# Two-layer transformer trunk: gated delta rule, indexed attention, convolutional feed-forward, gated embeddings

A Trainium2 kernel in Tile, and a series of changes to it. Each change is traced through the code, then its result is given.

Weights are streamed by DMA, split into a high and a low F32R part by ScalarE and VectorE, and multiplied on TensorE into `mm` PSUM tiles by the generators `gemm_t_steps` and `gemm_steps`. The gated delta layer runs eight head groups; for each it computes keys, queries, values and a gate, inverts small triangular blocks on GpSimd, and solves and reads out on TensorE through `sp` and `bk` tiles. The work of one group is held in the generator `self.inter` and stepped between the matmuls of the next group, so that the small matmuls fill gaps. Data dependences and slot releases order the engines; `behind` adds compile-time edges that place the small matmuls after a chosen large one. At the last group the output projection is started early by `ahead`, with `self.loose` selecting `self.tail` instead of `self.recent`.

## The inputs

The reference program's inputs, by name, type and shape:

~~~text
x: float32 [1, 256, 2048]
p: float32 [2, 1, 256, 256]
gdn_w_in: float32 [1, 2048, 12352]
gdn_conv_w: float32 [1, 4, 8192]
gdn_a_log: float32 [1, 32]
gdn_dt_bias: float32 [1, 32]
gdn_norm_g: float32 [1, 128]
gdn_w_o: float32 [1, 4096, 2048]
dsa_w_in: float32 [1, 2048, 5264]
dsa_kidx_ln_g: float32 [1, 128]
dsa_kidx_ln_b: float32 [1, 128]
dsa_w_o: float32 [1, 2048, 2048]
rel_bias: float32 [32, 16]
ln1_g: float32 [2, 2048]
ln1_b: float32 [2, 2048]
ffn_w_gate: float32 [2, 2048, 5120]
ffn_w_up: float32 [2, 2048, 5120]
ffn_conv_w: float32 [2, 3, 5120]
ffn_w_down: float32 [2, 5120, 2048]
ln2_g: float32 [2, 2048]
ln2_b: float32 [2, 2048]
ple_w_proj: float32 [2, 256, 2048]
ple_w_gate: float32 [2, 2048, 2048]
~~~

## The kernel

This version passes the check below. Parts that the changes do not touch are left out, as marked.

~~~python
import itertools
import math
from contextlib import ExitStack
import numpy as np
import concourse.bass as bass
from concourse import mybir
F32 = mybir.dt.float32
F32R = mybir.dt.float32r
I32 = mybir.dt.int32
AF = mybir.ActivationFunctionType
ALU = mybir.AluOpType
PSUM = bass.MemoryType.PSUM
DRAM = bass.MemoryType.DRAM
P = 128
S = 256
D = 2048
KT = D // P
D_FF = 5120
ALPHA = 4.0 ** 0.25
LN_EPS = 1e-5
RMS_EPS = 1e-6
BIG = 3.0e38
SENT = -3.4e38
NR = 383
W_AHEAD = 1000
C_IDENT, C_TRI, C_QMIN, C_XINIT, C_ONES, C_REP, C_BLK, C_CMIN, C_CAUSAL = 0, 128, 256, 384, 640, 768, 896, 900, 1028
N_CONST = 1156
def constants():
# ... lines 29 to 47 left out
    return c, (np.arange(32)[:, None] == b[None, :]).astype(np.float32)
def bcast(ap, n, axis):
    dims = [list(x) for x in ap.ap]
    dims.insert(axis, [0, n])
    return bass.AP(tensor=ap.tensor, offset=ap.offset, ap=dims)
class Trunk:
    def __init__(self, nc, tc, ctx, t):
        self.low_last = False
        self.nc, self.tc, self.t = nc, tc, t
        pool = lambda **k: ctx.enter_context(tc.tile_pool(**k))
# ... lines 58 to 66 left out
        self.ident = self.const.tile([P, P], F32, tag="ident", name="ident")
        cst = self.cst = self.cp.tile([P, C_CMIN - P], F32, tag="cst", name="cst")
        self.tri = cst[:, C_TRI - P:C_TRI - P + P]
        self.xinit = cst[:, C_XINIT - P:C_XINIT - P + 256]
        self.ones = cst[:, C_ONES - P:C_ONES - P + P]
        self.rep = cst[:, C_REP - P:C_REP - P + P]
        self.blk = cst[:, C_BLK - P:C_BLK - P + 4]
        self.qmin = cst[:, C_QMIN - P:C_QMIN - P + P]
        self.xT = self.xtp.tile([P, KT, 2, S], F32R, tag="xT", name="xT")
        self.loose = False
        self.first, self.ready, self.inter = (), {}, iter(())
    def after(self, ins, to, sync=False):
        kind = mybir.DependencyClass.Sync if sync else mybir.DependencyClass.NoSync
        self.tc.add_manual_dep(ins.ins, to.ins.name, mybir.DependencyInfo(kind, mybir.DependencyReason.DATA),
                               reason="order")
    def behind(self, ins):
        self.after(ins, self.tail if self.loose else self.recent)
        return ins
    def weights(self, src, rows, nk, *cols, own=None):
        key = (src.tensor.name, src.offset, rows, cols)
        if key in self.ready:
            return self.ready.pop(key)
        nc = self.nc
        shape = [P, nk, sum(n for _, n in cols)]
        raw = self.wp.tile(shape, F32, tag="raw", name="raw")
        o = 0
        for c0, n in cols:
            nc.sync.dma_start(out=raw[:, :, o:o + n],
                              in_=src[rows:rows + nk * P, c0:c0 + n].rearrange("(k p) n -> p k n", p=P))
            o += n
        hi, lo = own or (self.hl.tile(shape, F32R, tag=k, name=k) for k in ("hi", "lo"))
        with self.tc.high_priority(offset=W_AHEAD):
            act = nc.scalar.activation(hi, raw, AF.Copy)
            ins = nc.vector.tensor_tensor(lo, raw, hi.bitcast(F32), op=ALU.subtract)
        if self.first:
            for y, to in zip((act, ins), self.first):
                self.after(y, to)
            self.first = ()
        self.split_by = act, ins
        return hi, lo
    def early(self, *args, own=None):
        src, rows, nk, *cols = args
        self.ready[src.tensor.name, src.offset, rows, tuple(cols)] = self.weights(*args, own=own)
    def gemm_t_steps(self, src, c0, n, x, done, kt=KT):
        nc = self.nc
        for c in range(c0, c0 + n, 256):
            w = min(256, c0 + n - c)
            nt = [(o, min(P, w - o)) for o in range(0, w, P)]
            ps = [self.mm.tile([P, 512], F32, tag="mm", name="mm_ps") for _ in nt]
# ... lines 116 to 140 left out
    def gemm_steps(self, src, c0, n, x, kt, done, also=(), end=1, held=None, pin=False):
        nc = self.nc
        cols = ((c0, n), *also)
        n = sum(m for _, m in cols)
        ps = [self.mm.tile([P, 512], F32, tag="mm", name="b_ps") for _ in range(2)]
        nk = min(1 << (1024 // n).bit_length() - 1, kt)
        starts = list(range(0, kt, nk))
        for group in [[k0] for k0 in starts[:-end]] + [starts[-end:]]:
            last = group[-1] == starts[-1]
            parts = []
            for k0 in group:
                m = min(nk, kt - k0)
                hi, lo = self.weights(src, k0 * P, m, *cols)
                parts += [(k0 + k, hi[:, k, :], lo[:, k, :]) for k in range(m)]
            if last and held is not None:
                held()
            behind = self.last if last and (pin or held is not None) else None
            for halves in ((0,), (1,)) if last else (range(2),):
                for k, hi, lo in parts:
                    for a in halves:
                        xh, xl = (x(k)[:, j, a * P:(a + 1) * P] for j in range(2))
                        ins = nc.tensor.matmul(ps[a][:, :n], xh, hi, start=k == 0, stop=False)
                        if behind is not None:
                            self.after(ins, behind)
                        self.before = self.recent = nc.tensor.matmul(ps[a][:, :n], xl, hi, start=False, stop=False)
                    next(self.inter, None)
                for k, hi, lo in parts:
                    for a in halves:
                        self.last = self.recent = nc.tensor.matmul(ps[a][:, :n], x(k)[:, 0, a * P:(a + 1) * P], lo,
                                                                   start=False, stop=k == kt - 1)
                next(self.inter, None)
                if last:
                    done(a, ps[a][:, :n])
            yield
    def parted(self, pool, name, n):
        a = self.big.tile([P, 32, 2, S], F32R, tag="big", name=name + "A")
        b = pool.tile([P, n - 32, 2, S], F32R, tag=name + "B", name=name + "B") if n > 32 else None
        return lambda k: a[:, k] if k < 32 else b[:, k - 32]
    @staticmethod
    def go_(*steps):
        steps = list(steps)
        while steps:
            steps = [g for g in steps if next(g, steps) is not steps]
    def gemm_t(self, *args):
        self.go_(self.gemm_t_steps(*args))
    def gemm(self, *args, **how):
        self.go_(self.gemm_steps(*args, **how))
    def fold(self, pool, out, ps):
        nc = self.nc
        m = ps.shape[0]
        t = pool.tile([P, S], F32, tag="fold", name="fold", bufs=2)
        nc.scalar.activation(t[:m], ps[:, S:], AF.Copy)
        nc.vector.tensor_tensor(out, ps[:, :S], t[:m], op=ALU.add)
    def split(self, hi, lo, src):
        return (self.nc.scalar.activation(hi, src, AF.Copy),
                self.nc.vector.tensor_tensor(lo, src, hi.bitcast(F32), op=ALU.subtract))
    def to_xT(self, xT, x, a, k0, to=None):
        ps = self.sp.tile([P, 4, P], F32, tag="sp", name="t_ps")
# ... lines 199 to 203 left out
    def rows(self, pool, src, n, tag, bufs=1, start=None):
        r = pool.tile([P, n], F32, tag=tag, name=tag, bufs=bufs)
        ins = self.nc.gpsimd.dma_start(out=r, in_=bass.AP(tensor=src.tensor, offset=src.offset, ap=[[0, P], [1, n]]))
        if start is not None:
            self.after(ins, start, sync=True)
        return r
    def residual(self, xb, ps, st):
        self.nc.vector.scalar_tensor_tensor(xb, xb, ALPHA, ps, op0=ALU.mult, op1=ALU.add)
        self.nc.vector.bn_stats(st, xb)
    def moments(self, pool, st, eps):
        nc = self.nc
        mv = pool.tile([P, 2], F32, tag="mv", name="mv", bufs=4)
# ... lines 216 to 218 left out
    def rsqrt(self, pool, z, n):
        nc = self.nc
        y = pool.tile([P, n], F32, tag=f"rs{n}", name=f"rs{n}", bufs=4)
        t = pool.tile([P, n], F32, tag=f"rt{n}", name=f"rt{n}", bufs=2)
        yi = y.bitcast(I32)
        nc.vector.tensor_scalar(yi, z.bitcast(I32), 1, None, op0=ALU.logical_shift_right)
        nc.vector.tensor_scalar(yi, yi, -1.0, 1597463007.0, op0=ALU.mult, op1=ALU.add)
        nc.vector.tensor_scalar(z, z, -0.5, None, op0=ALU.mult)
        for _ in range(3):
            nc.vector.tensor_tensor(t, y, y, op=ALU.mult)
            nc.vector.tensor_tensor(t, t, z, op=ALU.mult)
            nc.vector.scalar_tensor_tensor(y, t, 1.5, y, op0=ALU.add, op1=ALU.mult)
        return y
    def scale_of(self, pool, st, a):
        nc = self.nc
        mv = pool.tile([P, 2], F32, tag="lmv", name="lmv", bufs=2)
        w = pool.tile([P, 4], F32, tag="lw", name="lw", bufs=2)
# ... lines 236 to 247 left out
    def layer_norm(self, pool, g, b, gb, copies):
        nc, x, xT = self.nc, self.x, self.xT
        (_, r0, nm0), (m1, r1, _) = self.scales
        with self.tc.high_priority():
# ... lines 252 to 255 left out
            for k0 in range(0, KT, 2):
# ... lines 257 to 263 left out
                ps = self.sp.tile([P, 2, S], F32, tag="bk" if k0 % 4 else "sp", name="n_ps")
# ... lines 265 to 269 left out
                xb = pool.tile([P, 2, S], F32, tag="xb", name="xb", bufs=2)
# ... lines 271 to 290 left out
            def apply(halves=range(2)):
                for a in halves:
                    nc.vector.tensor_tensor(x[:, a, cs], x[:, a, cs], gr, op=ALU.mult)
                    nc.vector.tensor_tensor(x[:, a, cs], x[:, a, cs], br, op=ALU.add)
            return apply
        return affine
    def gdn_gates(self, pool, w, gk):
        nc, t = self.nc, self.t
        ab, dt, al, gr = w[:64, 0:S], w[:, 256:288], w[:, 288:320], w[:64, 320:448]
        def done(n, ps):
            with self.tc.high_priority():
                self.fold(pool, ab, ps)
# ... lines 303 to 305 left out
        ps = self.sp.tile([P, 2, 64], F32, tag="sp", name="ab_ps")
# ... lines 307 to 324 left out
        self.beta = gk.tile([P, 2, 32], F32, tag="beta", name="beta")
# ... lines 326 to 328 left out
        self.gc = gk.tile([P, 2, 32], F32, tag="gc", name="gc")
        self.ngc = gk.tile([P, 2, 32], F32, tag="ngc", name="ngc")
        self.gout = gk.tile([P, 32], F32, tag="go", name="go")
        g64 = g.rearrange("p a h -> p (a h)")
        pc = self.sp.tile([P, 256], F32, tag="sp", name="gc_ps")
# ... lines 334 to 340 left out
        self.grow = self.dr.tile([64, P], F32, tag="grow", name="grow", bufs=1)
        nc.gpsimd.dma_start(out=self.grow, in_=gr)
    def gdn(self, ahead):
        nc, tc, t = self.nc, self.tc, self.t
        oT = self.oT = self.big.tile([P, 32, 2, S], F32R, tag="big", name="oT")
        with tc.tile_pool(name="gk", bufs=1) as gk, tc.tile_pool(name="gw", bufs=1) as pool:
            cw = gk.tile([P, 4, 64], F32, tag="cw", name="cw")
            ng = gk.tile([P, 1], F32, tag="ng", name="ng")
            xs = [pool.tile([P, 4, S], F32, tag=k, name="x_in", bufs=2 if k == "qd" else 1)
                  for k in ("qd", "qd", "zs", "u")]
            w = pool.tile([P, 1024], F32, tag="L", name="gates")
            def load(nb):
                k0 = 4 * nb
                if not nb:
                    src, shape = t["gdn_w_in"], [P, 4, 256]
                    raw = self.wp.tile(shape, F32, tag="raw", name="raw")
                    tiles = [self.hl.tile(shape, F32R, tag=k, name=k) for k in ("hi", "lo")]
# ... lines 358 to 379 left out
    def gdn_groups(self, pool, gk, cw, ng, oT, load, gates, ahead):
        nc, t = self.nc, self.t
        w_in = t["gdn_w_in"]
        pm = pool.tile([P, 2, 4, P], F32, tag="pm", name="pm")
        nc.gpsimd.memset(pm, 0.0)
        LB = pool.tile([P, 2, 6, P], F32, tag="LB", name="LB")
        nc.gpsimd.memset(LB, 0.0)
        pair = lambda c, b: (0, 3, 5)[c] + b - c - 1
        pads = [pool.tile([P, 3 + S], F32, tag=f"pd{i}", name=f"pd{i}") for i in range(2)]
# ... lines 389 to 393 left out
        def conv(n0, out):
            def done(n, ps):
                pd = pads[n % 2]
                self.fold(pool, pd[:, 3:], ps)
                ac = pool.tile([P, S], F32, tag="ac", name="ac", bufs=2)
                w = cw[:, :, n0 + n]
                nc.scalar.activation(ac, pd[:, 3:], AF.Identity, scale=w[:, 3:4])
                for k in (2, 1, 0):
                    nc.vector.scalar_tensor_tensor(ac, pd[:, k:k + S], w[:, k:k + 1], ac, op0=ALU.mult, op1=ALU.add)
                o = out(n)
                block = lambda a: ac[:, a * P:(a + 1) * P].rearrange("p (b i) -> p b i", b=4)
                for o, c in zip(o, (block(0), block(1))) if isinstance(o, list) else ((o, ac),):
                    nc.scalar.activation(o, c, AF.Tanh, scale=0.5)
                    nc.vector.scalar_tensor_tensor(o, o, 1.0, c, op0=ALU.add, op1=ALU.mult)
            return done
        def decays(s):
            g = s["g"]
            dm = s["qd"] = pool.tile([P, 2, 4, P], F32, tag="qd", name="qd", bufs=2)
            nc.sync.dma_start(out=dm, in_=bass.AP(tensor=self.grow.tensor, offset=self.grow.offset + 4 * g * P,
                                                    ap=[[0, P], [32 * P, 2], [1, 4 * P]]))
            L = s["L"] = pool.tile([P, 4, 2, P], F32, tag="L", name="L")
            for a in range(2):
                for h in h4:
                    ins = nc.scalar.activation(L[:, h, a], dm[:, a, h], AF.Relu,
                                               bias=self.ngc[:, a, 4 * g + h:4 * g + h + 1])
                    if g:
                        self.behind(ins)
                nc.scalar.activation(L[:, :, a], L[:, :, a], AF.Exp, scale=-1.0)
        def causal(s):
            g, dm = s["g"], s["qd"]
            do = s["qo"] = pool.tile([P, 4, P], F32, tag="qo", name="qo", bufs=2)
            for h in h4:
                nc.scalar.activation(do[:, h], dm[:, 1, h], AF.Exp, bias=self.gout[:, 4 * g + h:4 * g + h + 1])
            n21 = s["n21"] = pool.tile([P, 4, P], F32, tag="n21", name="n21", bufs=2)
            nc.vector.tensor_tensor(five(n21), bcast(s["gram"][0][:, :, P:S], 2, 2), five(do), op=ALU.mult)
            for a in range(2):
                for h in h4:
                    gc = self.gc[:, a, 4 * g + h:4 * g + h + 1]
                    nc.vector.scalar_tensor_tensor(dm[:, a, h], dm[:, a, h], gc, self.qmin, op0=ALU.subtract, op1=ALU.min)
                nc.scalar.activation(dm[:, a], dm[:, a], AF.Exp)
            gt = s["gt"] = pool.tile([P, 2, 4, P], F32, tag="gt", name="gt")
            for a, ps in enumerate(s["gram"]):
                nc.vector.tensor_tensor(five(gt[:, a]), bcast(ps[:, :, 0:P], 2, 2), five(dm[:, a]), op=ALU.mult)
            lo = s["lo"] = self.dr.tile([32, 2, 4, 6, 32], F32, tag="lb", name="lo")
            for c in range(3):
                nc.sync.dma_start(out=lo.rearrange("k a h n j -> k (a h) (n j)")[:, :, 32 * pair(c, c + 1):][:, :, :96 - 32 * c],
                                  in_=gt[32 * c:32 * c + 32, :, :, 32 * c + 32:].rearrange("k a h i -> k (a h) i"))
            sq = s["sq"] = pool.tile([P, 2, S], F32, tag="y0", name="sq")
            nc.scalar.activation(sq, s["q"], AF.Square)
            xm = s["xm"] = pool.tile([P, 4, 16], F32, tag="xm", name="xm")
            nc.vector.tensor_tensor(xm, bcast(s["x8"].rearrange("p q e -> p (q e)"), 4, 1), bcast(self.blk, 16, 2),
                                    op=ALU.mult)
        def keys(g, rest=()):
            s = {"g": g}
            def out(x):
                def tile(n):
                    if not n:
                        s[x] = pool.tile([P, 2, S], F32, tag=x, name=x)
                    return s[x][:, n]
                return tile
            steps = (self.gemm_t_steps(w_in, 2048 + 256 * g, 256, self.xT, conv(16 + 2 * g, out("k"))),
                     self.gemm_t_steps(w_in, 256 * g, 256, self.xT, conv(2 * g, out("q"))))
            if not g:
                for nb in range(4):
                    load(nb)
                    if nb:
                        next(steps[1])
                    self.first = self.halves
                    next(steps[0])
                next(steps[1])
                next(gates)
            for i, x in enumerate(steps):
                for j, _ in enumerate(x):
                    if i and rest:
                        rest.pop(0)()
            return s
        def gram(k, y, pin=True):
            p1 = self.sp.tile([P, 2, S], F32, tag="sp", name="g1_ps")
            p2 = self.sp.tile([P, 2, P], F32, tag="sp", name="g2_ps")
            for j in range(2):
                for ins in (nc.tensor.matmul(p1[:, j], k[:, j, 0:P], y[:, j], start=True, stop=True),
                            nc.tensor.matmul(p2[:, j], k[:, j, P:S], y[:, j, P:S], start=True, stop=True)):
                    if pin:
                        self.behind(ins)
            return p1, p2
        def sums(s):
            g = s["g"]
            small = lambda tag, *shape: pool.tile([P, *shape], F32, tag=tag, name=tag, bufs=2)
            ss, ik = small("ss", 4), small("ik", 4)
            s["gram"] = gram(s["k"], s["k"], g > 0)
            for a, ps in enumerate(s["gram"]):
                for h in range(2):
                    d = pool.tile([P, P], F32, tag="sqs", name="dg")
                    nc.vector.scalar_tensor_tensor(d, ps[:, h, 0:P], 1.0, self.ident, op0=ALU.mult, op1=ALU.mult,
                                                   accum_out=ss[:, 2 * h + a:2 * h + a + 1])
            c, x8 = s["c"], s["x8"] = small("c", 2, 2, 2), small("x8", 2, 8)
            nc.vector.tensor_scalar(ss, ss, 4 * RMS_EPS, None, op0=ALU.add)
            rk = self.rsqrt(pool, ss, 4)
            nc.vector.tensor_tensor(ik, rk, rk, op=ALU.mult)
            jar = lambda ap: bcast(ap.rearrange("p (j a) -> p a j", a=2), 2, 3)
            beta = self.beta[:, :, 4 * g:4 * g + 4].rearrange("p a (j r) -> p a j r", r=2)
            nc.vector.tensor_tensor(c, beta, jar(ik), op=ALU.mult)
            flat = lambda ap: ap.rearrange("p a j r -> p (a j r)")
            nc.vector.tensor_scalar(x8[:, 1], flat(c), -1.0, None, op0=ALU.mult)
            sv = x8[:, 0].rearrange("p (a j r) -> p a j r", a=2, j=2)
            nc.vector.tensor_tensor(sv, beta, jar(rk), op=ALU.mult)
            nc.vector.tensor_scalar(x8[:, 0], x8[:, 0], 0.5, None, op0=ALU.mult)
            rd = s["rd"] = self.dr.tile([2, P], F32, tag="rd", name="rd")
            nc.sync.dma_start(out=rd.rearrange("j p -> p j"), in_=rk.rearrange("p (j a) -> p a j", a=2)[:, 1])
        def blocks(s):
            g, c, L = (s[x] for x in ("g", "c", "L"))
            p1, p2 = s["gram"]
            for a, ps in enumerate((p1, p2)):
                for h in h4:
                    nc.vector.scalar_tensor_tensor(L[:, h, a], ps[:, h // 2, 0:P], c[:, a, h // 2, h % 2:h % 2 + 1],
                                                   L[:, h, a], op0=ALU.mult, op1=ALU.mult)
            lt = self.dr.tile([8, 4, 32, 32], F32, tag="lt", name="lt")
            for b in range(4):
                nc.sync.dma_start(out=lt[:, b].rearrange("q i j -> i q j"),
                                    in_=L[32 * b:32 * b + 32, :, :, 32 * b:32 * b + 32].rearrange("p h a j -> p (h a) j"))
            ld = s["ld"] = pool.tile([P, 32, 32], F32, tag="ld", name="ld")
            for e in h4:
                nc.sync.dma_start(out=ld[32 * e:32 * e + 32], in_=bass.AP(tensor=lt.tensor, offset=lt.offset,
                                                                          ap=[[1024, 32], [1, 1024]]))
        def mixes(s):
            q, k, dm = (s[x] for x in ("q", "k", "qd"))
            pss = self.sp.tile([P, 4], F32, tag="sp", name="ss_ps")
            for h in range(2):
                for a in range(2):
                    self.behind(nc.tensor.matmul(pss[:, 2 * h + a:][:, 0:1], s["sq"][:, h, a * P:(a + 1) * P],
                                                 self.ones[:, 0:1], start=True, stop=True))
            ps8 = self.sp.tile([P, 16, 4], F32, tag="sp", name="s8_ps")
            self.behind(nc.tensor.matmul(ps8.rearrange("p e h -> p (e h)"), self.rep, s["xm"].rearrange("p b e -> p (b e)"),
                                         start=True, stop=True))
            xh = pool.tile([P, 16, 4], F32, tag="xm", name="xh")
            nc.vector.tensor_tensor(xh, ps8, bcast(self.blk, 16, 1), op=ALU.mult)
            s8 = s["s8"] = pool.tile([P, 4, 2, 2], F32, tag="s8", name="s8", bufs=2)
            nc.vector.tensor_reduce(s8.rearrange("p b q a -> p (b q a)"), xh, axis=mybir.AxisListType.X, op=ALU.add)
            wq = s["wq"] = pool.tile([P, 2, 2], F32, tag="wq", name="wq", bufs=2)
            nc.vector.tensor_scalar(wq.rearrange("p h a -> p (h a)"), pss, 4 * RMS_EPS, RMS_EPS * 128.0,
                                    op0=ALU.add, op1=ALU.mult)
            rr = pool.tile([P, 2, P], F32, tag="y0", name="rr")
            nc.sync.dma_start(out=rr, in_=bass.AP(tensor=s["rd"].tensor, offset=s["rd"].offset,
                                                  ap=[[0, P], [P, 2], [1, P]]))
            yield from pause(4)
            p1, p2 = gram(k, q)
            for a, ps in enumerate((p1, p2)):
                nc.vector.tensor_tensor(five(dm[:, a]), bcast(ps[:, :, 0:P], 2, 2), five(dm[:, a]), op=ALU.mult)
            nc.vector.tensor_tensor(five(s["qo"]), bcast(p1[:, :, P:S], 2, 2), five(s["qo"]), op=ALU.mult)
            yield from pause(3)
            nc.vector.tensor_tensor(five(s["n21"]), bcast(rr, 2, 2), five(s["n21"]), op=ALU.mult)
        def substitute(s):
            ld = s["ld"]
            xi = pool.tile([P, 8, 32], F32, tag="xi", name="xi")
            tmp = pool.tile([P, 8, 32], F32, tag="xt", name="xt")
            nc.gpsimd.tensor_copy(xi, self.xinit.rearrange("p (c j) -> p c j", c=8))
            for i in range(31):
                w, m = 31 - i, i // 4 + 1
                nc.gpsimd.tensor_tensor(tmp[:, :m, :w], bcast(ld[:, i + 1:, i], m, 1),
                                        xi[:, :m, i:i + 1].to_broadcast([P, m, w]), op=ALU.mult)
                nc.gpsimd.tensor_tensor(xi[:, :m, i + 1:], xi[:, :m, i + 1:], tmp[:, :m, :w], op=ALU.subtract)
            tt = s["tt"] = self.dr.tile([8, 4, 8, 4, 32], F32, tag="tt", name="tt")
            for e in range(4):
                nc.gpsimd.dma_start(out=tt[:, :, :, e].rearrange("q b c j -> (q b) c j"), in_=xi[32 * e:32 * e + 32])
        def inverses(s):
            for h in h4:
                nc.gpsimd.dma_start(out=pm[32 * h:32 * h + 32, :, :, 32 * h:32 * h + 32].rearrange("p a b j -> p (a b) j"),
                                    in_=s["tt"][2 * h:2 * h + 2].rearrange("a b c e j -> (c e) (a b) j"))
            for h in h4:
                for a in range(2):
                    nc.sync.dma_start(out=LB[32 * h:32 * h + 32, a, :, 32 * h:32 * h + 32], in_=s["lo"][:, a, h])
        def values(s):
            g = s["g"]
            v = [pool.tile([P, 4, 4, 32], F32, tag=f"v{a}", name="v", bufs=1 + a) for a in range(2)]
            steps = self.gemm_t_steps(w_in, 4096 + 512 * g, 512, self.xT,
                                      conv(32 + 4 * g, lambda n: [x[:, :, n] for x in v]))
            if not g:
# ... lines 571 to 574 left out
                front(s)
                substitute(s)
            self.go_(steps)
            def turn(a):
                vs = pool.tile([P, 4, P], F32, tag="vs", name="vs")
                ps = self.sp.tile([P, 4, P], F32, tag="bk" if a else "sp", name="v_ps")
                for b in range(4):
                    self.behind(nc.tensor.transpose(ps[:, b], v[a][:, b].rearrange("p h i -> p (h i)"), self.ident))
                for b in range(4):
                    nc.scalar.activation(vs[:, b], ps[:, b], AF.Identity, scale=s["s8"][:, b, 0, a:a + 1])
                s["vs"] = vs
            s["v1"], s["turn"] = v[1], turn
            return [lambda: turn(0)]
        def zgate(s, rest):
            zs = s["zs"] = pool.tile([P, 2, 512], F32, tag="zs", name="zs")
            def done(a, ps):
                nc.scalar.activation(zs[:, a], ps, AF.Tanh, scale=0.5)
                nc.vector.scalar_tensor_tensor(zs[:, a], zs[:, a], 1.0, ps, op0=ALU.add, op1=ALU.mult)
            for j, _ in enumerate(self.gemm_steps(w_in, 8192 + 512 * s["g"], 512, lambda k: self.xT[:, k], KT, done)):
                if j and rest:
                    rest.pop(0)()
        def solve(s):
            u = s["u"] = pool.tile([P, 2, 4, P], F32, tag="u", name="u")
            bank = lambda name: self.sp.tile([P, P], F32, tag="bk", name=name)
            for a in range(2):
                if a:
                    ps = self.sp.tile([P, 4, 4, 32], F32, tag="bk", name="x_ps")
                    for h in h4:
                        self.behind(nc.tensor.matmul(ps[:, :, h], u[:, 0, h],
                                                     s["n21"][:, h].rearrange("p (b i) -> p b i", b=4),
                                                     start=True, stop=True))
                    with self.tc.high_priority():
                        nc.vector.scalar_tensor_tensor(s["v1"], ps, -2.0, s["v1"], op0=ALU.mult, op1=ALU.add)
                    yield from pause(2)
                    s["turn"](1)
                    yield from pause(2)
                y = pool.tile([P, 4, P], F32, tag="y", name="ys", bufs=2)
                for b in range(4):
                    r = s["vs"][:, b]
                    if b:
                        ps = bank("l_ps")
                        for c in range(b):
                            self.behind(nc.tensor.matmul(ps, LB[:, a, pair(c, b)], y[:, c], start=not c, stop=c == b - 1))
                        r = pool.tile([P, P], F32, tag="ts", name="ts")
                        with self.tc.high_priority():
                            nc.vector.scalar_tensor_tensor(r, ps, s["s8"][:, b, 1, a:a + 1], s["vs"][:, b],
                                                           op0=ALU.mult, op1=ALU.add)
                        yield from pause(2)
                    ps = bank("y_ps")
                    self.behind(nc.tensor.matmul(ps, pm[:, a, b], r, start=True, stop=True))
                    with self.tc.high_priority():
                        if b < 3:
                            nc.scalar.activation(y[:, b], ps, AF.Copy)
                        for h in h4:
                            nc.scalar.activation(u[32 * b:32 * b + 32, a, h], ps[32 * h:32 * h + 32], AF.Copy)
                    yield from pause(2)
                yield
        def outputs(s):
            g, u = s["g"], s["u"]
            ss = pool.tile([P, 2, 2, 2], F32, tag="oss", name="oss", bufs=2)
            f = pool.tile([P, 2, 2, 2], F32, tag="of", name="of", bufs=2)
            parts = []
            for a in range(2):
                ps = self.sp.tile([P, 4, P], F32, tag="bk", name="o_ps")
                for h in h4:
                    if a:
                        self.behind(nc.tensor.matmul(ps[:, h], s["qo"][:, h], u[:, 0, h], start=True, stop=False))
                    self.behind(nc.tensor.matmul(ps[:, h], s["qd"][:, a, h], u[:, a, h], start=not a, stop=True))
                sq = pool.tile([P, P], F32, tag="sqs", name="sqs")
                for h in h4:
                    nc.scalar.activation(sq, ps[:, h], AF.Square, accum_out=ss[:, a, h // 2, h % 2:h % 2 + 1])
                nc.vector.scalar_tensor_tensor(f[:, a], ss[:, a], 1.0 / 128, bcast(s["wq"][:, :, a], 2, 2),
                                               op0=ALU.mult, op1=ALU.add)
                parts.append(ps)
                yield from pause(2)
            fa = self.rsqrt(pool, f.rearrange("p a j r -> p (a j r)"), 8)
            def gate(a):
                ot = pool.tile([P, 4, P], F32, tag="y", name="ot", bufs=2)
                for h in h4:
                    ins = nc.vector.scalar_tensor_tensor(ot[:, h], parts[a][:, h], fa[:, 4 * a + h:4 * a + h + 1],
                                                         s["zs"][:, a, h * P:(h + 1) * P], op0=ALU.mult, op1=ALU.mult)
                def turn():
                    ps = self.sp.tile([P, 4, P], F32, tag="bk", name="ot_ps")
                    for h in h4:
                        t = self.behind(nc.tensor.transpose(ps[:, h], ot[:, h], self.ident))
                        if not h:
                            self.after(t, ins, sync=True)
                    hi = oT[:, 4 * g:4 * g + 4, 0, a * P:(a + 1) * P]
                    lo = oT[:, 4 * g:4 * g + 4, 1, a * P:(a + 1) * P]
                    nc.scalar.activation(hi, ps, AF.Identity, scale=ng)
                    nc.vector.scalar_tensor_tensor(lo, ps, ng, hi.bitcast(F32), op0=ALU.mult, op1=ALU.subtract)
                return turn
            rest.extend([gate(a) for a in range(2)])
        def finish(s, n):
            steps = [itertools.chain(pause(0 if s["g"] else 4), solve(s), outputs(s))]
            if n is not None:
                steps.append(itertools.chain(pause(20), mixes(n)))
            while steps:
                yield
                steps = [x for x in steps if next(x, steps) is not steps]
        def front(s):
            with self.tc.high_priority() if not s["g"] else ExitStack():
                decays(s)
                sums(s)
                blocks(s)
            causal(s)
        def flush():
            for _ in self.inter:
                pass
        rest, s = [], keys(0)
        for g in range(8):
            turn = values(s)
            if g < 7:
                if not g:
                    zgate(s, [])
                    self.inter = itertools.chain(pause(3), mixes(s))
                n = keys(g + 1)
                flush()
                rest.extend(turn)
                zgate(n, rest)
            else:
                self.loose = True
                ahead(3, ())
                flush()
                self.loose = False
                rest.extend(turn)
                ahead(3, rest)
            inverses(s)
            if g < 7:
                front(n)
                substitute(n)
                self.inter = finish(s, n)
                s = n
        self.inter = finish(s, None)
        ahead(4, ())
        flush()
        ahead(3, ())
        for turn in rest:
            turn()
    BLOCKS = ((0, 512), (512, 512), (1024, 512), (1536, 512))
    def project_steps(self, src, h, kt, i, **how):
        c, n = self.BLOCKS[i]
        def done(a, ps):
            self.residual(self.x[:, a, c:c + n], ps, self.st[:, a, i])
            if how:
                self.scales.append(self.scale_of(self.norm, self.st, a))
        return self.gemm_steps(src, c, n, h, kt, done, **how)
    def project(self, pool, src, h, kt, g, b, cols, prepare, lead, side=1, begun=None):
        nc, blocks = self.nc, self.BLOCKS
        self.st = pool.tile([P, 2, len(blocks), 6], F32, tag="st", name="st")
# ... lines 725 to 727 left out
        gb = pool.tile([P, 2 * KT], F32, tag="gb", name="gb")
# ... lines 729 to 733 left out
        def held():
            for x in lead:
                self.early(*x)
# ... lines 737 to 746 left out
    def ffn(self, i, affine):
        nc, tc, t = self.nc, self.tc, self.t
        with tc.tile_pool(name="hp", bufs=1) as hp, tc.tile_pool(name="fp", bufs=1) as pool:
            NF = D_FF // P
# ... lines 751 to 753 left out
            pads = [pool.tile([P, 2 + S], F32, tag=f"fpd{i}", name=f"fpd{i}") for i in range(2)]
            for pd in pads:
                nc.gpsimd.memset(pd[:, 0:2], 0.0)
            def gate(n, ps):
                pd = pads[n % 2]
                self.fold(pool, pd[:, 2:], ps)
                ac = gates[n] = pool.tile([P, S], F32, tag="fac", name="fac", bufs=3)
# ... lines 761 to 765 left out
            def up(n, ps):
                h = pool.tile([P, S], F32, tag="fh", name="fh", bufs=2)
                self.fold(pool, h, ps)
                nc.vector.tensor_tensor(h, h, gates[n], op=ALU.mult)
                self.split(hT(n)[:, 0], hT(n)[:, 1], h)
# ... lines 771 to 785 left out
    def lead(self, i):
        return [(self.t[k][i], 0, 4, (0, 256)) for k in ("ffn_w_gate", "ffn_w_up")]
    def prepare(self, i, pool):
        nc, t = self.nc, self.t
        cw = self.fcw = pool.tile([P, 3, D_FF // P], F32, tag="fcw", name="fcw")
        nc.gpsimd.dma_start(out=cw, in_=t["fconv_t"][i])
        pw = self.pw = pool.tile([P, 2, D], F32, tag="pw", name="pw")
        pt = pw[:, 0, D - 512:].rearrange("p (k t) -> p k t", k=2)
        nc.gpsimd.dma_start(out=pt, in_=t["p_t"][i])
        pT = pool.tile([P, 2, 2, S], F32R, tag="pT", name="pT")
        self.split(pT[:, :, 0], pT[:, :, 1], pt)
        left = [0, 1, 2, 3]
        def fetch():
            for j in range(2):
                own = [self.xT[:, k:k + 2].rearrange("p k a s -> p k (a s)") for k in (8 + 4 * j, 10 + 4 * j)]
                self.early(t["ple_w_proj"][i], 0, 2, (left[j] * 512, 512), own=own)
# ... lines 802 to 810 left out
    def ple(self, i, affine, xT=None, out=None):
        nc, tc, t, x = self.nc, self.tc, self.t, self.x
        rest = []
        def turn():
            if rest:
                rest.pop(0)()
        with tc.tile_pool(name="pp", bufs=1) as pool:
            def done(nb):
                cs = slice(nb * 512, (nb + 1) * 512)
                def f(a, ps):
                    s = pool.tile([P, 512], F32, tag="sg", name="sg", bufs=2)
                    nc.scalar.activation(s, ps, AF.Sigmoid)
                    nc.vector.tensor_tensor(s, s, self.pw[:, a, cs], op=ALU.mult)
                    nc.vector.tensor_tensor(x[:, a, cs], x[:, a, cs], s, op=ALU.add)
                    if out is not None:
                        nc.sync.dma_start(out=out[0, a * P:(a + 1) * P, cs], in_=x[:, a, cs])
                    if xT is not None:
                        rest.append(lambda: self.to_xT(xT, x[:, a, cs], a, nb * 4))
                return f
# ... lines 830 to 855 left out
    def distances(self, pool):
        nc, t = self.nc, self.t
        rb = pool.tile([32, 16], F32, tag="rb", name="rb")
        nc.gpsimd.dma_start(out=rb, in_=t["rel_bias"])
        oh = pool.tile([32, NR], F32, tag="xb", name="oh", bufs=2)
        nc.gpsimd.dma_start(out=oh, in_=t["onehot"])
        yield
        ps = self.sp.tile([16, NR], F32, tag="sp", name="f_ps")
        nc.tensor.matmul(ps, rb, oh, start=True, stop=True)
        fs = pool.tile([16, NR], F32, tag="xb", name="fs", bufs=2)
        nc.vector.tensor_copy(fs, ps)
        fd = self.dr.tile([16, NR], F32, tag="fd", name="fd", bufs=1)
        nc.gpsimd.dma_start(out=fd, in_=fs)
        R = 16 * NR
        fx = self.fx = self.dr.tile([P, R + 1], F32, tag="fx", name="fx", bufs=1)
# ... lines 871 to 875 left out
    def dsa(self, pool, xT, oT, rest):
# ... lines 877 to 880 left out
        masks = pool.tile([P, 2, P], F32, tag="masks", name="masks")
        nc.gpsimd.dma_start(out=masks, in_=t["cst"][:, C_CMIN:].rearrange("p (m j) -> p m j", m=2))
        wi = pool.tile([P, 2, 16], F32, tag="wi", name="wi")
        kiT = pool.tile([P, S], F32, tag="kiT", name="kiT")
        ki = pool.tile([P, 2, P + 16], F32, tag="ki", name="ki")
        v = pool.tile([P, 2, 512], F32, tag="vv", name="vv")
        NI, NV = P + 16, 184
        def keys_values(a, ps):
            nc.scalar.activation(ki[:, a], ps[:, :NI], AF.Copy)
            nc.scalar.activation(v[:, a, :NV], ps[:, NI:], AF.Copy)
        def keys():
            mv = pool.tile([P, 2, 2], F32, tag="kmv", name="kmv")
            z = pool.tile([P, 2], F32, tag="kz", name="kz")
            for a in range(2):
                st = pool.tile([P, 6], F32, tag="kst", name="kst", bufs=2)
                nc.vector.bn_stats(st, ki[:, a, :P])
                nc.vector.bn_aggr(mv[:, a], st)
            nc.vector.tensor_scalar(z, mv[:, :, 1], LN_EPS, None, op0=ALU.add)
            r = self.rsqrt(pool, z, 2)
            for a in range(2):
                y = ki[:, a, :P]
                nc.vector.scalar_tensor_tensor(y, y, mv[:, a, 0:1], g, op0=ALU.subtract, op1=ALU.mult)
                nc.vector.scalar_tensor_tensor(y, y, r[:, a:a + 1], b, op0=ALU.mult, op1=ALU.add)
            nc.vector.tensor_scalar(wi, ki[:, :, P:], 1.0 / (4.0 * math.sqrt(128.0)), None, op0=ALU.mult)
        def turn():
            pt = self.sp.tile([P, 2, P], F32, tag="sp", name="ki_ps")
            for a in range(2):
                nc.tensor.transpose(pt[:, a], ki[:, a, :P], self.ident)
            nc.vector.tensor_copy(kiT, pt.rearrange("p a s -> p (a s)"))
        sc = [pool.tile([P, span[a]], F32, tag=f"sc{a}", name=f"sc{a}") for a in range(2)]
# ... lines 911 to 917 left out
        def at_once():
            while due:
                due.pop(0)[1]()
        def index(h, ps):
            qi = pool.tile([P, S], F32, tag="qi", name="qi", bufs=2)
# ... lines 923 to 927 left out
        def score(h, qi):
            p2 = self.sp.tile([P, 3 * P], F32, tag="sp", name="sc_ps")
# ... lines 930 to 933 left out
            rl = pool.tile([P, 3 * P], F32, tag="rl", name="rl", bufs=2)
# ... lines 935 to 948 left out
        bias = [pool.tile([P, 16, span[a]], F32, tag=f"bias{a}", name=f"bias{a}") for a in range(2)]
# ... lines 950 to 968 left out
        for a in range(2):
            dg = sc[a][:, span[a] - P:]
            nc.vector.tensor_tensor(dg, dg, masks[:, 0], op=ALU.min)
            for i in range(8):
                m8 = pool.tile([P, 8], F32, tag="m8", name="m8", bufs=2)
# ... lines 974 to 980 left out
        kT = pool.tile([P, 4, S], F32, tag="kT", name="kT")
        self.gemm_t(w_in, 2048, 512, xT, lambda n, ps: self.fold(pool, kT[:, n], ps))
        def attend(h, ps):
            j = h // 4
            q = pool.tile([P, S], F32, tag="qq", name="qq", bufs=2)
            self.fold(pool, q, ps)
            lg = self.sp.tile([P, 3 * P], F32, tag="sp", name="lg_ps")
            pr = pool.tile([P, 3 * P], F32, tag="pr", name="pr", bufs=2)
            sl = (slice(0, P), slice(P, 3 * P))
            sm = pool.tile([P, 4], F32, tag="sm", name="sm", bufs=2)
# ... lines 991 to 1000 left out
            pT = pool.tile([P, 3, P], F32, tag="prT", name="prT", bufs=2)
            def turn():
                tp = self.sp.tile([P, 3, P], F32, tag="bk", name="tp_ps")
                for m in range(3):
                    self.after(nc.tensor.transpose(tp[:, m], pr[:, m * P:(m + 1) * P], self.ident), self.tail)
                nc.scalar.activation(pT, tp, AF.Copy)
            def mix():
                po = self.sp.tile([P, S], F32, tag="bk", name="po_ps")
# ... lines 1009 to 1018 left out
    def run(self, out):
        nc, tc, t = self.nc, self.tc, self.t
        begun = [self.project_steps(t["gdn_w_o"], lambda k: self.oT[:, k], 32, i) for i in range(2)]
        def ahead(n, rest):
            for j in range(n):
                for g in begun:
                    next(g)
                    if j and rest:
                        rest.pop(0)()
        self.gdn(ahead)
        xp = tc.alloc_tile_pool(name="xp", bufs=1, side="right")
        x = self.x = xp.tile([P, 2, D], F32, tag="x", name="x")
        nc.sync.dma_start(out=x, in_=t["x"].rearrange("(a q) d -> q a d", q=P))
        pp = tc.alloc_tile_pool(name="pw0", bufs=1, side="right")
        with tc.tile_pool(name="l1", bufs=1) as pool:
# ... lines 1034 to 1036 left out
        big = self.big.tile([P, 32, 2, S], F32R, tag="big", name="xT2")
# ... lines 1038 to 1040 left out
        with tc.tile_pool(name="da", bufs=1) as pool:
            self.dsa(pool, xT, aT, rest)
        pp = tc.alloc_tile_pool(name="pw1", bufs=1, side="right")
        with tc.tile_pool(name="l1", bufs=1) as pool:
# ... lines 1045 to 1050 left out
_SQUEEZE = ("x", "gdn_w_in", "gdn_conv_w", "gdn_a_log", "gdn_dt_bias", "gdn_norm_g", "gdn_w_o",
            "dsa_w_in", "dsa_kidx_ln_g", "dsa_kidx_ln_b", "dsa_w_o")
_KEEP = ("p", "rel_bias", "ln1_g", "ln1_b", "ln2_g", "ln2_b", "ffn_w_gate", "ffn_w_up", "ffn_conv_w",
         "ffn_w_down", "ple_w_proj", "ple_w_gate")
def kernel(**inputs):
# ... lines 1056 to 1073 left out
    for n, a in host.items():
        arrays[f"in_{n}"] = a
        t[n] = nc.dram_tensor(f"in_{n}", a.shape, mybir.dt.from_np(a.dtype), kind="ExternalInput").ap()
    out = nc.dram_tensor("out_0", (1, S, D), F32, kind="ExternalOutput").ap()
# ... lines 1078 to 1082 left out
~~~

## The check

Each version is built for the chip and then run in the instruction-level simulator with its race detector on. The run must end, and the outputs must be finite and agree with the reference within bounds. A version can fail by a data race (a PSUM bank conflict among them), a semaphore race, a deadlock, NaN or inf, wrong values, a read of memory that it has not written, or a refusal by the build. The simulator fills memory that was never written with NaN and refuses most reads of bytes that still belong to an earlier tile. Tile gives a tile its slot at its first write; tiles of one tag take their slots in the order in which the code first writes them, while other ready work may be reordered; a deadlock over slots is found when the kernel is built.

## Change 1, to the kernel above

~~~diff
--- before.py
+++ after.py
@@ -162,12 +162,12 @@
                         ins = nc.tensor.matmul(ps[a][:, :n], xh, hi, start=k == 0, stop=False)
                         if behind is not None:
                             self.after(ins, behind)
-                        self.before = self.recent = nc.tensor.matmul(ps[a][:, :n], xl, hi, start=False, stop=False)
+                        self.before = nc.tensor.matmul(ps[a][:, :n], xl, hi, start=False, stop=False)
                     next(self.inter, None)
                 for k, hi, lo in parts:
                     for a in halves:
-                        self.last = self.recent = nc.tensor.matmul(ps[a][:, :n], x(k)[:, 0, a * P:(a + 1) * P], lo,
-                                                                   start=False, stop=k == kt - 1)
+                        self.last = nc.tensor.matmul(ps[a][:, :n], x(k)[:, 0, a * P:(a + 1) * P], lo,
+                                                     start=False, stop=k == kt - 1)
                 next(self.inter, None)
                 if last:
                     done(a, ps[a][:, :n])
@@ -419,11 +419,13 @@
                     if g:
                         self.behind(ins)
                 nc.scalar.activation(L[:, :, a], L[:, :, a], AF.Exp, scale=-1.0)
+                yield
         def causal(s):
             g, dm = s["g"], s["qd"]
             do = s["qo"] = pool.tile([P, 4, P], F32, tag="qo", name="qo", bufs=2)
             for h in h4:
                 nc.scalar.activation(do[:, h], dm[:, 1, h], AF.Exp, bias=self.gout[:, 4 * g + h:4 * g + h + 1])
+            yield
             n21 = s["n21"] = pool.tile([P, 4, P], F32, tag="n21", name="n21", bufs=2)
             nc.vector.tensor_tensor(five(n21), bcast(s["gram"][0][:, :, P:S], 2, 2), five(do), op=ALU.mult)
             for a in range(2):
@@ -431,9 +433,12 @@
                     gc = self.gc[:, a, 4 * g + h:4 * g + h + 1]
                     nc.vector.scalar_tensor_tensor(dm[:, a, h], dm[:, a, h], gc, self.qmin, op0=ALU.subtract, op1=ALU.min)
                 nc.scalar.activation(dm[:, a], dm[:, a], AF.Exp)
+                yield
+            yield
             gt = s["gt"] = pool.tile([P, 2, 4, P], F32, tag="gt", name="gt")
             for a, ps in enumerate(s["gram"]):
                 nc.vector.tensor_tensor(five(gt[:, a]), bcast(ps[:, :, 0:P], 2, 2), five(dm[:, a]), op=ALU.mult)
+            yield
             lo = s["lo"] = self.dr.tile([32, 2, 4, 6, 32], F32, tag="lb", name="lo")
             for c in range(3):
                 nc.sync.dma_start(out=lo.rearrange("k a h n j -> k (a h) (n j)")[:, :, 32 * pair(c, c + 1):][:, :, :96 - 32 * c],
@@ -486,6 +491,7 @@
                     d = pool.tile([P, P], F32, tag="sqs", name="dg")
                     nc.vector.scalar_tensor_tensor(d, ps[:, h, 0:P], 1.0, self.ident, op0=ALU.mult, op1=ALU.mult,
                                                    accum_out=ss[:, 2 * h + a:2 * h + a + 1])
+            yield
             c, x8 = s["c"], s["x8"] = small("c", 2, 2, 2), small("x8", 2, 8)
             nc.vector.tensor_scalar(ss, ss, 4 * RMS_EPS, None, op0=ALU.add)
             rk = self.rsqrt(pool, ss, 4)
@@ -500,6 +506,7 @@
             nc.vector.tensor_scalar(x8[:, 0], x8[:, 0], 0.5, None, op0=ALU.mult)
             rd = s["rd"] = self.dr.tile([2, P], F32, tag="rd", name="rd")
             nc.sync.dma_start(out=rd.rearrange("j p -> p j"), in_=rk.rearrange("p (j a) -> p a j", a=2)[:, 1])
+            yield
         def blocks(s):
             g, c, L = (s[x] for x in ("g", "c", "L"))
             p1, p2 = s["gram"]
@@ -507,6 +514,7 @@
                 for h in h4:
                     nc.vector.scalar_tensor_tensor(L[:, h, a], ps[:, h // 2, 0:P], c[:, a, h // 2, h % 2:h % 2 + 1],
                                                    L[:, h, a], op0=ALU.mult, op1=ALU.mult)
+                yield
             lt = self.dr.tile([8, 4, 32, 32], F32, tag="lt", name="lt")
             for b in range(4):
                 nc.sync.dma_start(out=lt[:, b].rearrange("q i j -> i q j"),
@@ -515,6 +523,7 @@
             for e in h4:
                 nc.sync.dma_start(out=ld[32 * e:32 * e + 32], in_=bass.AP(tensor=lt.tensor, offset=lt.offset,
                                                                           ap=[[1024, 32], [1, 1024]]))
+            yield
         def mixes(s):
             q, k, dm = (s[x] for x in ("q", "k", "qd"))
             pss = self.sp.tile([P, 4], F32, tag="sp", name="ss_ps")
@@ -572,7 +581,12 @@
                 next(gates, None)
                 next(steps)
                 next(steps)
-                front(s)
+                with self.tc.high_priority():
+                    for x in (decays, sums, blocks):
+                        for _ in x(s):
+                            pass
+                for _ in causal(s):
+                    pass
                 substitute(s)
             self.go_(steps)
             def turn(a):
@@ -591,7 +605,7 @@
                 nc.scalar.activation(zs[:, a], ps, AF.Tanh, scale=0.5)
                 nc.vector.scalar_tensor_tensor(zs[:, a], zs[:, a], 1.0, ps, op0=ALU.add, op1=ALU.mult)
             for j, _ in enumerate(self.gemm_steps(w_in, 8192 + 512 * s["g"], 512, lambda k: self.xT[:, k], KT, done)):
-                if j and rest:
+                if rest:
                     rest.pop(0)()
         def solve(s):
             u = s["u"] = pool.tile([P, 2, 4, P], F32, tag="u", name="u")
@@ -668,16 +682,12 @@
         def finish(s, n):
             steps = [itertools.chain(pause(0 if s["g"] else 4), solve(s), outputs(s))]
             if n is not None:
-                steps.append(itertools.chain(pause(20), mixes(n)))
+                steps.append(itertools.chain(pause(8), mixes(n)))
             while steps:
                 yield
                 steps = [x for x in steps if next(x, steps) is not steps]
         def front(s):
-            with self.tc.high_priority() if not s["g"] else ExitStack():
-                decays(s)
-                sums(s)
-                blocks(s)
-            causal(s)
+            return itertools.chain(decays(s), sums(s), blocks(s), causal(s))
         def flush():
             for _ in self.inter:
                 pass
@@ -690,8 +700,11 @@
                     self.inter = itertools.chain(pause(3), mixes(s))
                 n = keys(g + 1)
                 flush()
-                rest.extend(turn)
+                inverses(s)
+                rest[:0] = turn + [lambda: None]
+                self.inter = front(n)
                 zgate(n, rest)
+                flush()
             else:
                 self.loose = True
                 ahead(3, ())
@@ -699,9 +712,8 @@
                 self.loose = False
                 rest.extend(turn)
                 ahead(3, rest)
-            inverses(s)
+                inverses(s)
             if g < 7:
-                front(n)
                 substitute(n)
                 self.inter = finish(s, n)
                 s = n
~~~

The change turns `decays`, `sums`, `blocks` and `causal` into generators run inside `zgate` through `self.inter`, moves `inverses(s)` earlier, reorders `rest`, and stops `gemm_steps` setting `self.recent`. Two things are to be checked: whether `v_ps` can take an `sp` slot while `g1_ps` and `g2_ps` wait for `causal`, and whether every `behind` edge to the older `self.recent` leaves a schedule without a cycle.

`gemm_steps` steps `self.inter` three times in each of `zgate`'s first seven weight groups. In the first group two steps trace `decays` and the third traces `gram`; `turn(0)` is popped next, so `v_ps` follows `g1_ps` and `g2_ps` in tag `sp`. `sp` has two slots (eight banks, less four for the two `begun` generators and two for `parts`), so it waits for the `gt` multiplies on the twelfth step. Those need `dm` and the gram banks; neither `blocks` nor `causal` reads `v_ps` or `vs`. The gram banks drain without `v_ps`, which then takes a slot.

`gemm_steps` no longer writes `self.recent`, so throughout `zgate` and `ahead` it holds an instruction traced before them. `front(n)` waits for no `zgate` matmul and `solve` for no project matmul. Under `ahead(3, ())` `behind` takes `self.tail`, which `gemm_steps` never sets, so `outputs` reaches `gate`, the one `zs` slot frees, and `zgate` gives up its two `b_ps` banks.

`inverses(s)` follows the `flush()`, by which the last reads of `pm` and `LB` have been traced, and precedes the `front(n)` that writes the next `lo`.

Verdict: it passes the check.

Result: the version passed the check.

## Change 2, to the kernel above

~~~diff
--- before.py
+++ after.py
@@ -73,14 +73,13 @@
         self.blk = cst[:, C_BLK - P:C_BLK - P + 4]
         self.qmin = cst[:, C_QMIN - P:C_QMIN - P + P]
         self.xT = self.xtp.tile([P, KT, 2, S], F32R, tag="xT", name="xT")
-        self.loose = False
         self.first, self.ready, self.inter = (), {}, iter(())
     def after(self, ins, to, sync=False):
         kind = mybir.DependencyClass.Sync if sync else mybir.DependencyClass.NoSync
         self.tc.add_manual_dep(ins.ins, to.ins.name, mybir.DependencyInfo(kind, mybir.DependencyReason.DATA),
                                reason="order")
     def behind(self, ins):
-        self.after(ins, self.tail if self.loose else self.recent)
+        self.after(ins, self.recent)
         return ins
     def weights(self, src, rows, nk, *cols, own=None):
         key = (src.tensor.name, src.offset, rows, cols)
@@ -440,9 +439,6 @@
                                   in_=gt[32 * c:32 * c + 32, :, :, 32 * c + 32:].rearrange("k a h i -> k (a h) i"))
             sq = s["sq"] = pool.tile([P, 2, S], F32, tag="y0", name="sq")
             nc.scalar.activation(sq, s["q"], AF.Square)
-            xm = s["xm"] = pool.tile([P, 4, 16], F32, tag="xm", name="xm")
-            nc.vector.tensor_tensor(xm, bcast(s["x8"].rearrange("p q e -> p (q e)"), 4, 1), bcast(self.blk, 16, 2),
-                                    op=ALU.mult)
         def keys(g, rest=()):
             s = {"g": g}
             def out(x):
@@ -522,8 +518,11 @@
                 for a in range(2):
                     self.behind(nc.tensor.matmul(pss[:, 2 * h + a:][:, 0:1], s["sq"][:, h, a * P:(a + 1) * P],
                                                  self.ones[:, 0:1], start=True, stop=True))
+            xm = pool.tile([P, 4, 16], F32, tag="xm", name="xm")
+            nc.vector.tensor_tensor(xm, bcast(s["x8"].rearrange("p q e -> p (q e)"), 4, 1), bcast(self.blk, 16, 2),
+                                    op=ALU.mult)
             ps8 = self.sp.tile([P, 16, 4], F32, tag="sp", name="s8_ps")
-            self.behind(nc.tensor.matmul(ps8.rearrange("p e h -> p (e h)"), self.rep, s["xm"].rearrange("p b e -> p (b e)"),
+            self.behind(nc.tensor.matmul(ps8.rearrange("p e h -> p (e h)"), self.rep, xm.rearrange("p b e -> p (b e)"),
                                          start=True, stop=True))
             xh = pool.tile([P, 16, 4], F32, tag="xm", name="xh")
             nc.vector.tensor_tensor(xh, ps8, bcast(self.blk, 16, 1), op=ALU.mult)
@@ -532,15 +531,14 @@
             wq = s["wq"] = pool.tile([P, 2, 2], F32, tag="wq", name="wq", bufs=2)
             nc.vector.tensor_scalar(wq.rearrange("p h a -> p (h a)"), pss, 4 * RMS_EPS, RMS_EPS * 128.0,
                                     op0=ALU.add, op1=ALU.mult)
-            rr = pool.tile([P, 2, P], F32, tag="y0", name="rr")
-            nc.sync.dma_start(out=rr, in_=bass.AP(tensor=s["rd"].tensor, offset=s["rd"].offset,
-                                                  ap=[[0, P], [P, 2], [1, P]]))
             yield from pause(4)
             p1, p2 = gram(k, q)
             for a, ps in enumerate((p1, p2)):
                 nc.vector.tensor_tensor(five(dm[:, a]), bcast(ps[:, :, 0:P], 2, 2), five(dm[:, a]), op=ALU.mult)
             nc.vector.tensor_tensor(five(s["qo"]), bcast(p1[:, :, P:S], 2, 2), five(s["qo"]), op=ALU.mult)
-            yield from pause(3)
+            rr = pool.tile([P, 2, P], F32, tag="y0", name="rr")
+            nc.sync.dma_start(out=rr, in_=bass.AP(tensor=s["rd"].tensor, offset=s["rd"].offset,
+                                                  ap=[[0, P], [P, 2], [1, P]]))
             nc.vector.tensor_tensor(five(s["n21"]), bcast(rr, 2, 2), five(s["n21"]), op=ALU.mult)
         def substitute(s):
             ld = s["ld"]
@@ -693,12 +691,11 @@
                 rest.extend(turn)
                 zgate(n, rest)
             else:
-                self.loose = True
-                ahead(3, ())
+                ahead(6, ())
                 flush()
-                self.loose = False
                 rest.extend(turn)
-                ahead(3, rest)
+                for x in rest: x()
+                rest.clear()
             inverses(s)
             if g < 7:
                 front(n)
~~~

The change drops `self.loose`, writes `xm` and loads `rr` later in `mixes`, and at the last group runs `ahead(6, ())`, the flush and then all of `rest`. Two things are to be checked: whether matmuls that `finish` places behind `self.recent` under `ahead` hold up no `mm` slot those project matmuls need, and whether `xm` and `rr` find their `xm` and `y0` slots released by earlier readers.

`zgate` of group 7 runs at g = 6, and its `done` must write `zs` to empty two `b_ps` banks. `gw` has `bufs=1`, so group 6's `zs` keeps that slot until `gate` in `outputs`, the last part of `finish`. PSUM has eight banks; `gram` keeps two in `sp` and `parts` two in `bk`, so `mm` has at most four.

`ahead(6, ())` steps `begun[0]`, which holds two `b_ps` through all 32 k, then `begun[1]`, which wants two more: six tiles for four slots. `gemm_steps` sets `self.recent` to its `xl` and `lo` matmuls, and `behind` takes it here too, so group 6's `o_ps` matmuls, or the `solve` matmuls that they need, stand behind a `begun[1]` matmul. That matmul waits for `zgate`'s banks, `zgate` for `zs`, `zs` for `gate`, and `gate` for `o_ps`. The circle is closed.

The other place holds: `xm` follows the `xh` that `tensor_reduce` has read, and `rr` follows the `sq` that the `pss` matmuls have read, all traced earlier. The kernel cannot be scheduled.

Verdict: it deadlocks.

Result: the version deadlocked.

~~~text
DeadlockException: Deadlock detected!
Tile zs_7155 (needed by I-7320, InstActivation from kernel.py::589) is waiting for a slot of tag 'zs' (without tag= or offset=, a tile's tag is its name) of pool 'gw' (bufs=1); all of that tag's slots are held by zs_6167.
Tile b_ps_7870 (needed by I-7878, InstMatmult from kernel.py::161) is waiting for a slot of tag 'mm' of pool 'mm' (bufs=4); all of that tag's slots are held by b_ps_7156, b_ps_7157, b_ps_7826, b_ps_7827.
Tile hi_8035 (needed by I-8037, InstActivation from kernel.py::98) is waiting for a slot of tag 'hi' (without tag= or offset=, a tile's tag is its name) of pool 'hl' (bufs=3); all of that tag's slots are held by hi_7874, hi_7929, hi_7993.
[cut]
~~~

## Change 3, to the kernel above

~~~diff
--- before.py
+++ after.py
@@ -73,14 +73,14 @@
         self.blk = cst[:, C_BLK - P:C_BLK - P + 4]
         self.qmin = cst[:, C_QMIN - P:C_QMIN - P + P]
         self.xT = self.xtp.tile([P, KT, 2, S], F32R, tag="xT", name="xT")
-        self.loose = False
+        self.six = False
         self.first, self.ready, self.inter = (), {}, iter(())
     def after(self, ins, to, sync=False):
         kind = mybir.DependencyClass.Sync if sync else mybir.DependencyClass.NoSync
         self.tc.add_manual_dep(ins.ins, to.ins.name, mybir.DependencyInfo(kind, mybir.DependencyReason.DATA),
                                reason="order")
     def behind(self, ins):
-        self.after(ins, self.tail if self.loose else self.recent)
+        self.after(ins, self.tail if self.six else self.recent)
         return ins
     def weights(self, src, rows, nk, *cols, own=None):
         key = (src.tensor.name, src.offset, rows, cols)
@@ -440,9 +440,6 @@
                                   in_=gt[32 * c:32 * c + 32, :, :, 32 * c + 32:].rearrange("k a h i -> k (a h) i"))
             sq = s["sq"] = pool.tile([P, 2, S], F32, tag="y0", name="sq")
             nc.scalar.activation(sq, s["q"], AF.Square)
-            xm = s["xm"] = pool.tile([P, 4, 16], F32, tag="xm", name="xm")
-            nc.vector.tensor_tensor(xm, bcast(s["x8"].rearrange("p q e -> p (q e)"), 4, 1), bcast(self.blk, 16, 2),
-                                    op=ALU.mult)
         def keys(g, rest=()):
             s = {"g": g}
             def out(x):
@@ -522,8 +519,11 @@
                 for a in range(2):
                     self.behind(nc.tensor.matmul(pss[:, 2 * h + a:][:, 0:1], s["sq"][:, h, a * P:(a + 1) * P],
                                                  self.ones[:, 0:1], start=True, stop=True))
+            xm = pool.tile([P, 4, 16], F32, tag="xm", name="xm")
+            nc.vector.tensor_tensor(xm, bcast(s["x8"].rearrange("p q e -> p (q e)"), 4, 1), bcast(self.blk, 16, 2),
+                                    op=ALU.mult)
             ps8 = self.sp.tile([P, 16, 4], F32, tag="sp", name="s8_ps")
-            self.behind(nc.tensor.matmul(ps8.rearrange("p e h -> p (e h)"), self.rep, s["xm"].rearrange("p b e -> p (b e)"),
+            self.behind(nc.tensor.matmul(ps8.rearrange("p e h -> p (e h)"), self.rep, xm.rearrange("p b e -> p (b e)"),
                                          start=True, stop=True))
             xh = pool.tile([P, 16, 4], F32, tag="xm", name="xh")
             nc.vector.tensor_tensor(xh, ps8, bcast(self.blk, 16, 1), op=ALU.mult)
@@ -532,15 +532,14 @@
             wq = s["wq"] = pool.tile([P, 2, 2], F32, tag="wq", name="wq", bufs=2)
             nc.vector.tensor_scalar(wq.rearrange("p h a -> p (h a)"), pss, 4 * RMS_EPS, RMS_EPS * 128.0,
                                     op0=ALU.add, op1=ALU.mult)
-            rr = pool.tile([P, 2, P], F32, tag="y0", name="rr")
-            nc.sync.dma_start(out=rr, in_=bass.AP(tensor=s["rd"].tensor, offset=s["rd"].offset,
-                                                  ap=[[0, P], [P, 2], [1, P]]))
             yield from pause(4)
             p1, p2 = gram(k, q)
             for a, ps in enumerate((p1, p2)):
                 nc.vector.tensor_tensor(five(dm[:, a]), bcast(ps[:, :, 0:P], 2, 2), five(dm[:, a]), op=ALU.mult)
             nc.vector.tensor_tensor(five(s["qo"]), bcast(p1[:, :, P:S], 2, 2), five(s["qo"]), op=ALU.mult)
-            yield from pause(3)
+            rr = pool.tile([P, 2, P], F32, tag="y0", name="rr")
+            nc.sync.dma_start(out=rr, in_=bass.AP(tensor=s["rd"].tensor, offset=s["rd"].offset,
+                                                  ap=[[0, P], [P, 2], [1, P]]))
             nc.vector.tensor_tensor(five(s["n21"]), bcast(rr, 2, 2), five(s["n21"]), op=ALU.mult)
         def substitute(s):
             ld = s["ld"]
@@ -693,10 +692,10 @@
                 rest.extend(turn)
                 zgate(n, rest)
             else:
-                self.loose = True
+                self.six = True
                 ahead(3, ())
                 flush()
-                self.loose = False
+                self.six = False
                 rest.extend(turn)
                 ahead(3, rest)
             inverses(s)
~~~

The change renames the flag `loose` to `six`, moves the writing of `xm` from `causal` into `mixes`, and issues the `rr` load after the second `gram` without the pause. Two things are to be checked: whether `behind` still selects `self.tail` throughout the same `ahead(3, ())` and flush, and whether `xm` and `rr` get the `xm` and `y0` slots only after `xh` and `sq` are read.

`self.six` is created in `__init__`, read in `behind`, set True before `ahead(3, ())` and False after `flush()`: the four lines that named `loose`. In that span `gemm_steps` sets `self.before`, `self.recent` and `self.last`, not `self.tail`, so `finish` goes behind an instruction older than any project matmul. `zgate` of group 7 holds two `mm` banks and the two `begun` generators want four; eight PSUM banks, less two for `gram` and two for `parts`, leave at most four. `outputs` of group 6 waits for no project matmul: `gate` frees the single `zs`, `zgate` writes its own, and its two banks go to `begun[1]`.

Tag `xm` has one slot. `xm` is read by the `ps8` matmul; `xh` follows and is read by `tensor_reduce` before the next group's `xm`. In `y0`, the `pss` matmuls read `sq`, `rr` follows, and the `n21` multiply reads it before the next `causal` writes `sq`. Each of these tiles takes a slot whose readers were traced before it, and `solve` of that group comes after the flush.

Verdict: it passes the check.

Result: the version passed the check.
